# Adaptive-norm transformer block: latent attention, gated linear attention, convolutional gated FFN

A Trainium2 kernel in raw Bass, and a series of changes to it. Each change is traced through the code, then its result is given.

The sync engine streams weight units of 256 rows by 512 columns through the four slots of `raw`; the scalar engine rounds each into `w_hi`, the vector engine writes the remainder into `w_lo`, and the tensor engine multiplies the parts into the banks of `ps`. The engines run as separate programs in one block, and counting semaphores such as `lo_done`, `tile_ready`, `tile_half` and `tile_empty` order them, with thresholds computed from unit and tile numbers. In the FFN loop of 11 passes, part 0 brings four tiles through `conv_in` into `conv_a` and a gelu, and part 1 brings four through `conv_in` into the two slots of `conv_v`; the vector engine adds the remaining convolution taps, multiplies the two into `hid_f`, and the product is split into `hid[:, :, 0]` and `hid[:, :, 1]`. The last projection reads the 44 tiles of `hid` in four groups of 22 units. `gate_gain` prepares the gain `gg_f` from `gpost_f`, and the normalised result is added to `x1` and stored.

## The inputs

The reference program's inputs, by name, type and shape:

~~~text
x: float32 [1, 256, 2048]
c: float32 [1, 2048]
positions: int32 [1, 256]
w_ada: float32 [1, 2048, 12288]
b_ada: float32 [1, 12288]
g_pre_mix: float32 [1, 2048]
w_in: float32 [1, 2048, 11088]
g_q_lat: float32 [1, 512]
w_q_up: float32 [1, 512, 1536]
g_kv_lat: float32 [1, 256]
w_kv_up: float32 [1, 256, 2048]
w_gla_gate_up: float32 [1, 16, 1024]
b_gla_gate: float32 [1, 1024]
g_gla_out: float32 [1, 512]
w_branch_a: float32 [1, 1024, 2048]
w_branch_b: float32 [1, 2048, 2048]
w_mix_out: float32 [1, 2048, 2048]
g_post_mix: float32 [1, 2048]
g_pre_ffn: float32 [1, 2048]
w_ffn_up: float32 [1, 2048, 11264]
conv_w: float32 [1, 3, 11264]
conv_b: float32 [1, 11264]
w_ffn_down: float32 [1, 5632, 2048]
g_post_ffn: float32 [1, 2048]
~~~

## The kernel

This version passes the check below. Parts that the changes do not touch are left out, as marked.

~~~python
from contextlib import ExitStack
import numpy as np
import concourse.bass as bass
from concourse import mybir
P = 128
F32 = mybir.dt.float32
F32R = mybir.dt.float32r
I32 = mybir.dt.int32
U8 = mybir.dt.uint8
ALU = mybir.AluOpType
ACT = mybir.ActivationFunctionType
AX = mybir.AxisListType.X
D = 2048
S = 256
NT = S // P
H = 8
NOPE, ROPE, VD = 128, 64, 128
QR, KVR = 512, 256
GH = 4
DK, DV = D // 2 // GH, D // GH
GR = 16
TAU = 16.0
FF = 5632
KT = D // P
EPS = 1e-6
THETA = 10000.0
C_Q = 0
C_KV = C_Q + QR
C_KR = C_KV + KVR
C_GQ = C_KR + ROPE
C_GK = C_GQ + GH * DK
C_GV = C_GK + GH * DK
C_LR = C_GV + GH * DV
C_OG = C_LR + GR
C_GA = C_OG + GH * DV
C_GB = C_GA + D
UC = 512
AC = 1024
RING = 4
ADA_BLOCK = D // P * (D // AC)
MLA_SCALE = float(NOPE + ROPE) ** -0.5
GLA_SCALE = float(DK) ** -0.5
LEVELS = 9
V_BADA, V_C, V_GPRE = 0, 96, 112
V_GQ, V_GKV, V_BGLA, V_GOUT, V_GFFN, V_CB = 128, 132, 134, 142, 146, 162
V_CW = 256
V_END = V_CW + 3 * 2 * FF // P
GROUPS = ([("misc", 8, 4), ("qlat", 8, 4)] + [("gq", 8, 4)] * 2
# ... lines 49 to 52 left out
def starts(name):
    u = t = p = 0
    a = 2 * ADA_BLOCK
    for kind, nu, nt in GROUPS:
        if kind == name:
            return u, t, p, a
        u, t, p = u + nu, t + nt, p + nu // 2 - 1
        if nu in (4, 8) and a < 6 * ADA_BLOCK:
            a += nu // 2
    return u, t, p, a
UNITS = starts("end")[0]
FIRST_OF = {g[0]: starts(g[0]) for g in GROUPS}
def level_masks():
    j, i = np.arange(P)[:, None], np.arange(P)[None, :]
    out = [i == j]
    for lv in range(1, LEVELS - 1):
        h = 1 << (lv - 1)
        out.append((i // (2 * h) == j // (2 * h)) & (j % (2 * h) < h) & (i % (2 * h) >= h))
    return np.concatenate(out, axis=1).astype(np.int32)
def constants():
    ident = np.eye(P, dtype=np.float32)
    rot = np.zeros((P, P), np.float32)
    for b in (0, ROPE):
        for m in range(ROPE // 2):
            rot[b + m + ROPE // 2, b + m] = -1.0
            rot[b + m, b + m + ROPE // 2] = 1.0
    q, k = np.arange(P)[:, None], np.arange(P)[None, :]
    causal = np.where(k <= q, 0.0, -1e30).astype(np.float32)
    inv = 1.0 / (np.float32(THETA) ** (np.arange(0, ROPE, 2, dtype=np.float32) / np.float32(ROPE)))
    inv = np.tile(inv.astype(np.float32), 4)[:, None]
    return np.ascontiguousarray(np.concatenate([ident, rot, causal, inv], axis=1))
def build(nc, ap, out):
    (x, c, positions, w_ada, b_ada, g_pre_mix, w_in, g_q_lat, w_q_up, g_kv_lat, w_kv_up, w_gla_gate_up,
     b_gla_gate, g_gla_out, w_branch_a, w_branch_b, w_mix_out, g_post_mix, g_pre_ffn, w_ffn_up, conv_w,
     conv_b, w_ffn_down, g_post_ffn, const_f, const_m) = ap
    ctx = ExitStack()
    with ctx:
        def sb(name, shape, dt):
            return ctx.enter_context(nc.sbuf_tensor(name, shape, dt))
        def sem(name):
            return ctx.enter_context(nc.semaphore(name))
# ... lines 94 to 112 left out
        def at(kb, name, shape, dt, size_kb):
            words = 1
            for n in shape[1:]:
                words *= n
            assert words * 4 <= size_kb * 1024 and (kb + size_kb) * 1024 <= cap_kb, name
            with nc.sbuf_tensor(name + "_before", [P, max(kb, 0) * 256 + 8], F32):
                with nc.sbuf_tensor(name, shape, dt) as t:
                    pass
            return t
# ... lines 122 to 126 left out
        B = 16
# ... lines 128 to 136 left out
        xn_t = at(B + 48, "xn_t", [P, KT, S], F32, 16)
        h_f = at(B + 64, "h_f", [P, KT, S], F32, 16)
        junk = at(B + 80, "junk", [P, D], F32, 8)
        rows = at(B + 88, "rows", [P, 5, P], F32, 3)
        pos_i = at(B + 32, "pos_i", [P, S], I32, 1)
        pos_f = at(B + 33, "pos_f", [P, S], F32, 1)
        ang = at(B + 34, "ang", [P, S], F32, 1)
        turn = at(B + 35, "turn", [P, 2, S], F32, 2)
        red = at(B + 37, "red", [P, 2, S], F32, 2)
        masks_i = at(B + 39, "masks_i", [P, LEVELS - 1, P], I32, 4)
        lat = at(B + 48, "lat", [P, 6, S], F32, 6)
        lat_s = at(B + 54, "lat_s", [P, 6, 2, S], F32R, 12)
        lat_sq = at(B + 66, "lat_sq", [P, 6, S], F32, 6)
        q_rope_in = at(B + 72, "q_rope_in", [P, 4, S], F32, 4)
        rope_tmp = at(B + 76, "rope_tmp", [P, 2, S], F32, 2)
        lat_r = at(B + 78, "lat_r", [P, 2, S], F32, 2)
        q_nope = at(B + 96, "q_nope", [P, H, S], F32, 8)
        k_nope = at(B + 104, "k_nope", [P, H, S], F32, 8)
        v_mla = at(B + 112, "v_mla", [P, NT, H * VD], F32, 8)
# ... lines 156 to 184 left out
        h2t = at(B + 0, "h2t", [P, KT, 2, S], F32R, 32)
        hid = at(B + 32, "hid", [P, FF // P, 2, S], F32R, 88)
        f_tok = at(B + 0, "f_tok", [P, NT, D], F32, 16)
        gg_f = at(B + 16, "gg_f", [P, D], F32, 8)
        gpost_f = at(B + 24, "gpost_f", [P, D], F32, 8)
        junk_f = at(5, "junk_f", [P, UC], F32, 2)
        brow_f = at(13, "brow_f", [P, UC], F32, 2)
        ps = ctx.enter_context(nc.psum_tensor("ps", [P, 8, UC], F32))
        x_loaded, rows_loaded, const_loaded = sem("x_loaded"), sem("rows_loaded"), sem("const_loaded")
        gate_w_loaded, post_loaded, x_again_loaded = sem("gate_w_loaded"), sem("post_loaded"), sem("x_again_loaded")
        post_f_loaded, bias_f_loaded, stored = sem("post_f_loaded"), sem("bias_f_loaded"), sem("stored")
        raw_loaded = [sem(f"raw_loaded{r}") for r in range(RING)]
        ada_loaded = [sem(f"ada_loaded{r}") for r in range(RING)]
        hi_done, lo_done = sem("hi_done"), sem("lo_done")
        pairs_used = sem("pairs_used")
        tile_ready = sem("tile_ready")
        tile_half = sem("tile_half")
        tile_empty = sem("tile_empty")
        ada_used = sem("ada_used")
        acc_zero, acc_read = sem("acc_zero"), sem("acc_read")
# ... lines 205 to 235 left out
        def halves(t, h):
            v = t[:, :, :].rearrange("p d (b s h) -> p (d b) s h", s=2, h=h)
            return v[:, :, 0, :], v[:, :, 1, :]
        def spread(col, like):
            return col.to_broadcast(list(like.shape))
        class Steps:
            def __init__(self, eng, s):
                self.eng, self.s, self.n = eng, s, 0
            def mark(self, ins):
                ins.then_inc(self.s, 1)
                self.n = self.n + 1
            def wait(self):
                self.eng.wait_ge(self.s, self.n)
        block = ctx.enter_context(nc.Block())
        @block.sync
        def _(sp):
            def load_unit(u, r, src):
                if not isinstance(u, int) or u >= RING:
                    sp.wait_ge(lo_done, u - (RING - 1))
                sp.dma_start(raw[:, r], src).then_inc(raw_loaded[r], 16)
            def load_ada(a, r, src):
                if not isinstance(a, int) or a >= RING:
                    sp.wait_ge(ada_used, a - (RING - 1))
                sp.dma_start(ada[:, r], src).then_inc(ada_loaded[r], 16)
            def two_kt(w, row0, col0):
                return w[bass.ds(row0, 2 * P), bass.ds(col0, UC)].rearrange("(k p) n -> p k n", p=P)
            def ada_src(block_no, kt, half):
                return w_ada[bass.ds(kt * P, P), bass.ds(block_no * D + half * AC, AC)]
            def group(u0, nu, src, a0=None, a_block=None, a_kt=None, slot0=0):
                for j in range(nu):
                    load_unit(u0 + j, (slot0 + j) % RING, src(j))
                    if a0 is not None and j % 2 == 1:
                        n = j // 2
                        load_ada(a0 + n, n % RING, ada_src(a_block, a_kt + n // 2, n % 2))
            sp.dma_start(x_tok[:], x[0].rearrange("(t p) d -> p t d", p=P)).then_inc(x_loaded, 16)
            n_small = 0
            def small(dst, src):
                sp.dma_start(dst, src).then_inc(rows_loaded, 16)
            def as_rows(v):
                return v.rearrange("(r c) -> r c", c=P)
            for dst0, v in ((0, b_ada[0]), (96, c[0]), (112, g_pre_mix[0])):
                n = v.shape[0] // P
                small(rows[dst0:dst0 + n, 0, :], as_rows(v))
            for v0, v in ((V_GQ, g_q_lat[0]), (V_GKV, g_kv_lat[0]), (V_BGLA, b_gla_gate[0]), (V_GOUT, g_gla_out[0]),
                          (V_GFFN, g_pre_ffn[0]), (V_CB, conv_b[0])):
                n = v.shape[0] // P
                small(rows[v0 - P:v0 - P + n, 1, :], as_rows(v))
            cw = conv_w[0].rearrange("i (r c) -> (i r) c", c=P)
            for k in range(3):
                n = min(P, cw.shape[0] - k * P)
                small(rows[0:n, 2 + k, :], cw[k * P:k * P + n, :])
            sp.dma_start(fixed[:], const_f).then_inc(const_loaded, 16)
            sp.dma_start(masks_i[:, :, :].rearrange("p l n -> p (l n)"), const_m).then_inc(const_loaded, 16)
            sp.dma_start(pos_i[:], positions[0:1, :].to_broadcast([P, S])).then_inc(const_loaded, 16)
            for a in range(RING):
                load_ada(a, a, ada_src(0, a // 2, a % 2))
            with sp.Fori(1, KT // 2) as i:
                for r in range(RING):
                    load_ada(4 * i + r, r, ada_src(0, 2 * i + r // 2, r % 2))
            with sp.Fori(0, KT // 2) as i:
                for r in range(RING):
                    load_ada(ADA_BLOCK + 4 * i + r, r, ada_src(1, 2 * i + r // 2, r % 2))
# ... lines 298 to 316 left out
            for n in range(6):
# ... lines 318 to 320 left out
                for k in range(2):
                    if g < 2:
                        dst = raw[:, r, k, :].rearrange("p (h e) -> p h e", h=4)
                        sp.dma_start(dst, qv[:, 2 * j + k, 4 * g:4 * g + 4, 0:NOPE]).then_inc(raw_loaded[r], 8 * 2)
                    else:
                        dst = raw[:, r, k, :].rearrange("p (h e) -> p h e", h=H)
                        sp.dma_start(dst, qv[:, 2 * j + k, :, NOPE:NOPE + ROPE]).then_inc(raw_loaded[r], 8 * 2)
            u0 = FIRST_OF["kup"][0]
            kvv = w_kv_up.rearrange("(k p) (h e) -> p k h e", p=P, e=NOPE + VD)
# ... lines 330 to 339 left out
            with sp.Fori(0, 2) as g:
                group(u0 + 8 * g, 8, lambda j: two_kt(w_in, 256 * j, C_GK + UC * g), a0 + 4 * g, 3, 8 + 2 * g, s0)
            sp.wait_ge(tile_ready, FIRST_OF["gk"][1])
            sp.dma_start(w_gate[0:GR, :], w_gla_gate_up).then_inc(gate_w_loaded, 16)
            u0, _, _, a0 = FIRST_OF["gv"]
# ... lines 345 to 353 left out
            sp.wait_ge(og_psum, 8)
            sp.dma_start(gpost_m[:], g_post_mix[0:1, :].to_broadcast([P, D])).then_inc(post_loaded, 16)
            u0, _, _, a0 = FIRST_OF["ba"]
            with sp.Fori(0, 2) as g:
# ... lines 358 to 363 left out
            for b in range(4):
                c0 = 2 * D + b * UC
                sp.dma_start(brow_m[32 * b:32 * b + 1, :], b_ada[0:1, c0:c0 + UC]).then_inc(post_loaded, 16)
            u0, _, _, a0 = FIRST_OF["bb"]
            with sp.Fori(0, 4) as g:
                group(u0 + 8 * g, 8, lambda j: two_kt(w_branch_b, 256 * j, UC * g), a0 + 4 * g, 5, 2 * g, s0)
            sp.wait_ge(og_lo, 4)
            sp.dma_start(x_again[:], x[0].rearrange("(t p) d -> p t d", p=P)).then_inc(x_again_loaded, 16)
            u0, _, _, a0 = FIRST_OF["mix"]
            with sp.Fori(0, 4) as g:
                group(u0 + 8 * g, 8, lambda j: two_kt(w_mix_out, 256 * j, UC * g), a0 + 4 * g, 5, 8 + 2 * g, s0)
            u0 = FIRST_OF["ffn"][0]
            with sp.Fori(0, 11) as g:
                for part in range(2):
                    group(u0 + 16 * g + 8 * part, 8,
                          lambda j: two_kt(w_ffn_up, 256 * j, part * FF + UC * g), None, None, None, s0)
            for b in range(4):
                c0 = 5 * D + b * UC
                sp.dma_start(brow_f[32 * b:32 * b + 1, :], b_ada[0:1, c0:c0 + UC]).then_inc(bias_f_loaded, 16)
            u0, t0, _, _ = FIRST_OF["down"]
            for n in range(4):
                for j in range(22):
                    load_unit(u0 + 22 * n + j, (s0 + 22 * n + j) % RING, two_kt(w_ffn_down, 256 * j, UC * n))
                    if n == 0 and j == RING:
                        sp.wait_ge(tile_ready, t0)
                        sp.dma_start(gpost_f[:], g_post_ffn[0:1, :].to_broadcast([P, D])).then_inc(post_f_loaded, 16)
            for n in range(4):
                t, c0 = n // 2, (n % 2) * (D // 2)
                sp.wait_ge(out_ready, n + 1)
                sp.dma_start(out[0, t * P:(t + 1) * P, c0:c0 + D // 2], f_tok[:, t, c0:c0 + D // 2])\
                    .then_inc(stored, 16)
            sp.wait_ge(stored, 64)
        @block.tensor
        def _(pe):
            mm = nc.tensor.matmul
            def tile_free(t):
                if not isinstance(t, int) or t >= 4:
                    pe.wait_ge(tile_empty, t - 3)
            def feature_pair(u, t0, kt0, pairs, last, moving, slot, first):
                pe.wait_ge(lo_done, u + 2)
                for f in range(4):
# ... lines 405 to 416 left out
                    if last:
                        ins.then_inc(tile_ready, 1)
                if not last:
                    ins.then_inc(pairs_used, 1)
            def feature_group(u0, t0, nu, moving, slot, kt0=0):
                for j in range(0, nu, 2):
                    feature_pair(u0 + j, t0, kt0 + 2 * j, nu // 2, j == nu - 2, moving, (slot + j) % RING, j == 0)
            def token_group(u0, t0, nu, still, slot, bank0):
                for j in range(0, nu, 2):
                    first, last = j == 0, j == nu - 2
                    pe.wait_ge(lo_done, u0 + j + 2)
                    for t in range(NT):
                        if first:
                            tile_free(t0 + t)
                        o = ps[:, bank0 + t, :]
                        for i in range(2):
                            s = (slot + j + i) % RING
                            for k in range(2):
                                kt = 2 * (j + i) + k
                                tok = slice(t * P, (t + 1) * P)
                                start = first and i == 0 and k == 0
                                mm(o, still[:, kt, 0, tok], w_hi[:, s, k, :], start=start, stop=False)
                                mm(o, still[:, kt, 0, tok], w_lo[:, s, k, :], start=False, stop=False)
                                ins = mm(o, still[:, kt, 1, tok], w_hi[:, s, k, :], start=False,
                                         stop=last and i == 1 and k == 1)
                        if last:
                            ins.then_inc(tile_ready, 1)
                    if not last:
                        ins.then_inc(pairs_used, 1)
            def mod_columns(n_block, used):
                pe.wait_ge(ada_used, used)
                if n_block:
                    pe.wait_ge(mod_ready, n_block)
                for i in range(KT):
                    ins = mm(ps[:, 4, i:i + 1], acc[:, i * P:(i + 1) * P], ones[:, 0:1], start=True, stop=True)
                ins.then_inc(mod_psum, 1)
            pe.wait_ge(rows_loaded, 12 * 16)
            pe.wait_ge(const_loaded, 3 * 16)
            for k in range(5):
                n = (P, P - 6, P, P, V_END - V_CW - 2 * P)[k]
# ... lines 457 to 488 left out
            for n in range(8):
                f, s = n % 4, (u0 + n // 4) % RING
                tile_free(t0 + n)
                for k in range(2):
# ... lines 493 to 495 left out
                    ins = mm(ps[:, f, 0:S], w_lo[:, s, k, cols], lat_s[:, k, 0], start=False, stop=k == 1)
                ins.then_inc(tile_ready, 1)
            u0, t0, _, _ = FIRST_OF["vup"]
            pe.wait_ge(lo_done, u0 + 2)
            for n in range(4):
# ... lines 501 to 504 left out
                for k in range(2):
                    mm(ps[:, n, :], lat_s[:, k, 0, tok], w_hi[:, s, k, :], start=k == 0, stop=False)
                    mm(ps[:, n, :], lat_s[:, k, 0, tok], w_lo[:, s, k, :], start=False, stop=False)
                    ins = mm(ps[:, n, :], lat_s[:, k, 1, tok], w_hi[:, s, k, :], start=False, stop=k == 1)
                ins.then_inc(tile_ready, 1)
            def rope_rotate():
                pe.wait_ge(tile_empty, FIRST_OF["kup"][1])
                pe.wait_ge(lat_rms, 1)
                for i in range(4):
                    mm(ps[:, 4 + i // 2, (i % 2) * S:(i % 2 + 1) * S], rot[:], q_rope_in[:, i, :], start=True, stop=True)
                mm(ps[:, 6, 0:S], rot[:], k_rope_in[:], start=True, stop=True).then_inc(rot_ready, 1)
# ... lines 516 to 528 left out
            def transpose_probs(h):
                pe.wait_ge(probs_ready, h + 1)
                if h:
                    pe.wait_ge(pt_copied, h)
                for i in range(3):
                    ins = nc.tensor.transpose(ps[:, 5, i * P:(i + 1) * P], probs[:, h % 3, i * P:(i + 1) * P], ident[:])
                ins.then_inc(pt_ready, 1)
# ... lines 536 to 581 left out
            def gla_out(pr):
                if pr < 2:
                    pe.wait_ge(level_taken, LEVELS)
                    pe.wait_ge(tile_empty, FIRST_OF["og"][1])
                else:
# ... lines 587 to 596 left out
            def gla_norm_sum(hd):
                pe.wait_ge(og_squared, hd + 1)
                for i in range(4):
                    ins = mm(ps[:, 4 + hd // 2, (hd % 2) * S:(hd % 2 + 1) * S], ones[:], o_sq[:, i, :],
                             start=i == 0, stop=i == 3)
                ins.then_inc(og_summed, 1)
# ... lines 603 to 612 left out
            for g in range(4):
                for j in range(0, 8, 2):
                    first, last = j == 0, j == 6
                    pe.wait_ge(lo_done, u0 + 8 * g + j + 2)
                    for t in range(NT):
# ... lines 618 to 629 left out
                        if last:
                            ins.then_inc(tile_ready, 1)
                    if not last:
                        ins.then_inc(pairs_used, 1)
# ... lines 634 to 667 left out
            def gate_rows(used, brow):
                pe.wait_ge(ada_used, used)
                for b in range(4):
                    cols = slice(b * UC, (b + 1) * UC)
                    mm(ps[:, 4 + b, :], ones[:], acc[:, cols], start=True, stop=False)
                    row = slice(32 * b, 32 * b + 1)
                    ins = mm(ps[:, 4 + b, :], ones[row, :], brow[row, :], start=False, stop=True)
                ins.then_inc(gate_row, 1)
# ... lines 676 to 685 left out
            with pe.Fori(0, 2) as g:
                for n in range(2):
                    token_group(u0 + 16 * g + 8 * n, t0 + 4 * g + 2 * n, 8, merged, s0, 2 * n)
            pe.wait_ge(tile_empty, FIRST_OF["ffn"][1])
            pe.wait_ge(gg_ready, 1)
            pe.wait_ge(norm_1, 2)
            for b in range(8):
                for q in range(4):
                    kt, t = 2 * b + q // 2, q % 2
                    ins = nc.tensor.transpose(ps[:, b, q * P:(q + 1) * P], xn1[:, t, kt * P:(kt + 1) * P], ident[:])
                ins.then_inc(x1t_psum, 1)
            u0, t0, _, _ = FIRST_OF["ffn"]
            pe.wait_ge(h2_lo, 4)
            with pe.Fori(0, 11) as g:
                for part in range(2):
                    feature_group(u0 + 16 * g + 8 * part, t0 + 8 * g + 4 * part, 8, h2t, s0)
            pe.wait_ge(bias_f_loaded, 16 * 4)
            gate_rows(6 * ADA_BLOCK, brow_f)
            u0, t0, _, _ = FIRST_OF["down"]
            pe.wait_ge(hid_lo, FF // P)
            with pe.Fori(0, 2) as g:
                for n in range(2):
                    token_group(u0 + 44 * g + 22 * n, t0 + 4 * g + 2 * n, 22, hid, (s0 + 22 * n) % RING, 2 * n)
        @block.scalar
        def _(act):
            A = nc.scalar.activation
            own = Steps(act, act_step)
            def split(u, slot, loaded, free_sem, free_at):
                act.wait_ge(raw_loaded[slot], loaded)
                if free_sem is not None:
                    act.wait_ge(free_sem, free_at)
                A(w_hi[:, slot], raw[:, slot], ACT.Copy).then_inc(hi_done, 1)
            def loads(u):
                u_q, u_k = FIRST_OF["qup"][0], FIRST_OF["gk"][0]
                return 3 if u < 8 else 2 if u_q <= u < u_k else 1
            total = [0] * (UNITS + 1)
            for u in range(UNITS):
# ... lines 723 to 733 left out
            def half_tile(t, bank, scale=1.0):
                act.wait_ge(tile_ready, t + 1)
                if not isinstance(t, int) or t >= 2:
                    act.wait_ge(tile_empty, t - 1)
                A(cross[:, bank % 2], ps[:, bank, S:2 * S], ACT.Copy, scale=scale).then_inc(tile_half, 1)
# ... lines 739 to 746 left out
            A(vec[:, V_CW:UC], ps[:, 4, V_CW:UC], ACT.Copy)
            A(vec[:, UC:V_END], ps[:, 5, 0:V_END - UC], ACT.Copy).then_inc(vec_ready, 1)
            own.wait()
            A(c_act[:], vec[:, V_C:V_C + KT], ACT.Silu).then_inc(c_ready, 1)
            act.wait_ge(angle_ready, 1)
            A(cos_t[:], red[:, 0], ACT.Sin).then_inc(table_ready, 1)
# ... lines 753 to 798 left out
            for n in range(4):
                half, t = n // 2, n % 2
                act.wait_ge(tile_ready, t0 + n + 1)
                A(v_mla[:, t, half * UC + S:(half + 1) * UC], ps[:, n, S:UC], ACT.Copy).then_inc(tile_half, 1)
            def exps(h):
# ... lines 804 to 810 left out
            def copy_probs(h):
                act.wait_ge(pt_ready, h + 1)
                if h >= 2:
                    act.wait_ge(ctx_ready, h - 1)
                A(probs_t[:, h % 2], ps[:, 5, 0:3 * P], ACT.Copy).then_inc(pt_copied, 1)
            def context_hi(h):
                act.wait_ge(ctx_ready, h + 1)
                A(ot[:, h, 0], ps[:, 6, 0:S], ACT.Copy).then_inc(ctx_hi, 1)
# ... lines 819 to 827 left out
            def log_gate():
                act.wait_ge(gate_pre, 8)
                own.mark(A(dec[:], suf[:], ACT.Abs))
                own.wait()
                own.mark(A(dec[:], dec[:], ACT.Exp, scale=-1.0))
                own.wait()
                A(dec[:], dec[:], ACT.Ln, bias=ones[:, 0:1]).then_inc(gate_soft, 1)
# ... lines 835 to 854 left out
            for g in range(4):
# ... lines 856 to 865 left out
                for t in range(NT):
                    n = t0 + 2 * g + t
                    act.wait_ge(tile_ready, n + 1)
                    A(v_gla[:, t, g * UC + S:(g + 1) * UC], ps[:, n % 4, S:UC], ACT.Copy).then_inc(tile_half, 1)
            for g in range(4):
# ... lines 871 to 905 left out
            act.wait_ge(og_gated, 4)
            act.wait_ge(tile_ready, FIRST_OF["ba"][1])
            for q in range(4):
                A(og_s[:, 4 * q:4 * q + 4, 0], o_gla[:, 4 * q:4 * q + 4], ACT.Copy).then_inc(og_hi, 1)
# ... lines 910 to 917 left out
            with act.Fori(0, 4) as g:
# ... lines 919 to 922 left out
                act.wait_ge(merged_ready, g + 1)
                A(merged[:, bass.ds(4 * g, 4), 0], gate_b[:, bass.ds(4 * g, 4)], ACT.Copy).then_inc(merged_hi, 1)
            nc.scalar.preload_act_table(ACT.Sqrt)
            u0, t0, p0, _ = FIRST_OF["mix"]
            act.wait_ge(tile_empty, t0)
            act.wait_ge(merged_lo, 4)
            with act.Fori(0, 2) as g:
                for n in range(2):
                    for j in range(8):
                        split_at(u0 + 8 * n, j, t0 + 4 * g + 2 * n, p0 + 6 * g + 3 * n, g, nu=16)
                    for t in range(NT):
                        bank = 2 * n + t
                        act.wait_ge(tile_ready, t0 + 4 * g + bank + 1)
                        act.wait_ge(tile_half, t0 + 4 * g + bank)
                        A(junk_m[:, 0:UC], ps[:, bank, :], ACT.Square,
                          accum_out=stat[:, bass.ds(8 + 4 * t + 2 * g + n, 1)]).then_inc(tile_half, 1)
            act.wait_ge(sum_f, 1)
            A(stat[:, 18:20], stat[:, 16:18], ACT.Sqrt, bias=eps_t[:], scale=1.0 / D).then_inc(rms_y, 1)
# ... lines 941 to 959 left out
            with act.Fori(0, 11) as g:
                for part in range(2):
                    for j in range(8):
                        split_at(u0 + 8 * part, j, t0 + 8 * g + 4 * part, p0 + 6 * g + 3 * part, g, nu=16)
                    for f in range(6):
                        if f < 4:
                            half_tile(t0 + 8 * g + 4 * part + f, f)
                        if 0 <= f - 1 < 4:
                            n = f - 1
                            ft = part * (FF // P) + 4 * g + n
                            act.wait_ge(tile_empty, t0 + 8 * g + 4 * part + n + 1)
                            dst = conv_a[:, n] if part == 0 else conv_v[:, n % 2]
                            if part == 0 and n == 0:
                                act.wait_ge(hid_ready, 4 * g)
                            if part == 1 and n >= 2:
                                act.wait_ge(hid_ready, 4 * g + n - 1)
                            A(dst, conv_in[:, n, 2:S + 2], ACT.Identity,
                              bias=vec[:, bass.ds(V_CB + ft, 1)], scale=vec[:, bass.ds(V_CW + 2 * (2 * FF // P) + ft, 1)])\
                                .then_inc(conv_first, 1)
                        if 0 <= f - 2 < 4:
                            n = f - 2
                            if part == 0:
                                act.wait_ge(conv_done, 8 * g + n + 1)
                                A(conv_a[:, n], conv_a[:, n], ACT.Gelu_apprx_tanh).then_inc(gelu_done, 1)
                            else:
                                act.wait_ge(hid_ready, 4 * g + n + 1)
                                A(hid[:, bass.ds(4 * g + n, 1), 0].rearrange("p o t -> p (o t)"), hid_f[:, n % 2],
                                  ACT.Copy).then_inc(hid_hi, 1)
            nc.scalar.preload_act_table(ACT.Sqrt)
            u0, t0, p0, _ = FIRST_OF["down"]
            for g in range(2):
                for n in range(2):
                    for j in range(22):
                        split_at(u0 + 44 * g + 22 * n, j, t0 + 4 * g + 2 * n, p0 + 20 * g + 10 * n)
                    for t in range(NT):
                        bank = 2 * n + t
                        act.wait_ge(tile_ready, t0 + 4 * g + bank + 1)
                        act.wait_ge(tile_half, t0 + 4 * g + bank)
                        A(junk_f[:], ps[:, bank, :], ACT.Square,
# ... lines 999 to 1002 left out
        def _(dve):
            V = nc.vector
            own = Steps(dve, dve_step)
            def chain(ins):
                own.mark(ins)
                own.wait()
            def split(u, slot):
                dve.wait_ge(hi_done, u + 1)
                V.tensor_tensor(w_lo[:, slot], raw[:, slot], w_hi[:, slot].bitcast(F32), ALU.subtract)\
                    .then_inc(lo_done, 1)
            def clear_acc(n):
                if 1 <= n <= 4:
                    dve.wait_ge(mod_psum, n)
                if n == 5:
                    dve.wait_ge(gate_row, 1)
                V.memset(acc[:], 0.0).then_inc(acc_zero, 1)
                dve.wait_ge(acc_zero, n + 1)
            def ada_unit(a, slot, kt, half, loaded, guard=True):
                dve.wait_ge(ada_loaded[slot], loaded)
                if guard:
                    dve.wait_ge(ada_used, a - 1)
                part = acc[:, half * AC:(half + 1) * AC]
                V.scalar_tensor_tensor(part, ada[:, slot], c_act[:, bass.ds(kt, 1)], part, ALU.mult, ALU.add)\
                    .then_inc(ada_used, 1)
            def split_pairs(u0, nu, a=None, kt=None, g=None, per=8, extra=None):
                for j in range(nu):
                    u = u0 + 2 + j
                    if u < UNITS:
                        split(u if g is None else u + per * g, u % RING)
                    if j % 2 == 1:
                        if a is not None:
                            n = j // 2
                            av = a + n if g is None else a + n + (per // 2) * g
                            loaded = 16 * ((a + n) // RING + 1)
                            if g is not None:
                                loaded = loaded + 16 * (per // 2 // RING) * g
                            ada_unit(av, (a + n) % RING, kt + n // 2, n % 2, loaded)
                        if extra is not None:
                            extra()
            def sum_tile(t, bank, dst, scale=None):
                dve.wait_ge(tile_half, t + 1)
                if scale is None:
                    ins = V.tensor_tensor(dst, ps[:, bank, 0:S], cross[:, bank % 2], ALU.add)
                else:
                    ins = V.scalar_tensor_tensor(dst, ps[:, bank, 0:S], scale, cross[:, bank % 2], ALU.mult, ALU.add)
                ins.then_inc(tile_empty, 1)
            dve.wait_ge(const_loaded, 3 * 16)
            chain(V.tensor_copy(pos_f[:], pos_i[:]))
            chain(V.tensor_scalar(ang[:], pos_f[:], inv_freq[:, 0:1], None, ALU.mult))
            round_c = 12582912.0
            V.tensor_scalar(turn[:, 0], ang[:], float(0.5 / np.pi), 0.25, ALU.mult, ALU.add)
            chain(V.tensor_scalar(turn[:, 1], ang[:], float(0.5 / np.pi), None, ALU.mult))
            chain(V.tensor_scalar(turn[:], turn[:], round_c, None, ALU.add))
            chain(V.tensor_scalar(turn[:], turn[:], -round_c, None, ALU.add))
            for n in range(2):
                own.mark(V.scalar_tensor_tensor(red[:, n], turn[:, n], -6.28125, ang[:], ALU.mult, ALU.add))
            own.wait()
            for part in (-0.0019350051879882812, -3.019916050561733e-07):
                chain(V.scalar_tensor_tensor(red[:], turn[:], part, red[:], ALU.mult, ALU.add))
            chain(V.tensor_scalar(red[:, 0], red[:, 0], float(np.pi / 2), None, ALU.add))
            V.tensor_scalar(red[:], red[:], 3.1415925, -3.1415925, ALU.min, ALU.max).then_inc(angle_ready, 1)
            V.tensor_copy(masks[:], masks_i[:])
            dve.wait_ge(rms_x, 1)
            chain(V.reciprocal(stat[:, 2:4], stat[:, 2:4]))
            for t in range(NT):
                V.tensor_scalar(xn_tok[:, t], x_tok[:, t], stat[:, 2 + t:3 + t], None, ALU.mult).then_inc(norm_x, 1)
            dve.wait_ge(c_ready, 1)
            def take_mod(n, dst, base):
                dve.wait_ge(mod_psum, n + 1)
                return V.tensor_tensor(mod[:, dst], ps[:, 4, 0:KT], vec[:, base:base + KT], ALU.add)
            def one_plus_times(dst, gain):
                return V.scalar_tensor_tensor(mod[:, dst], mod[:, dst], 1.0, vec[:, gain:gain + KT], ALU.add, ALU.mult)
            for n in range(2):
                clear_acc(n)
# ... lines 1077 to 1160 left out
                def diagonal(v):
                    return v.rearrange("p (a b) -> p a b", b=2 * P)[:, :, 0:P]
# ... lines 1163 to 1168 left out
            def normalise(h):
                dve.wait_ge(exp_done, 2 * h + 2)
                k = h % 3
                chain(V.reciprocal(soft[:, k, 4:6], soft[:, k, 2:4]))
                V.tensor_scalar(probs[:, k, 0:P], probs[:, k, 0:P], soft[:, k, 4:5], None, ALU.mult)
                V.tensor_scalar(probs[:, k, P:3 * P], probs[:, k, P:3 * P], soft[:, k, 5:6], None, ALU.mult)\
                    .then_inc(probs_ready, 1)
            def context_lo(h):
                dve.wait_ge(ctx_hi, h + 1)
                V.tensor_tensor(ot[:, h, 1], ps[:, 6, 0:S], ot[:, h, 0].bitcast(F32), ALU.subtract).then_inc(ctx_lo, 1)
# ... lines 1179 to 1187 left out
            def gate_bias(n):
                dve.wait_ge(gate_psum, n + 1)
                for i in range(4):
                    ft = 4 * n + i
                    V.tensor_scalar(suf[:, ft], ps[:, 6 + i // 2, (i % 2) * S:(i % 2 + 1) * S],
                                    vec[:, V_BGLA + ft:V_BGLA + ft + 1], None, ALU.add).then_inc(gate_pre, 1)
            def log_decay():
                dve.wait_ge(gate_soft, 1)
# ... lines 1196 to 1201 left out
            def products(lv):
                h = 1 << (lv - 1)
                dve.wait_ge(dec_ready, lv)
                dve.wait_ge(level_ready, lv)
                V.tensor_tensor(halves(qk, h)[1], halves(q_gla, h)[1], halves(dec, h)[1], ALU.mult)
                V.tensor_tensor(halves(qk, h)[0], halves(k_gla, h)[0], halves(dec, h)[0], ALU.mult).then_inc(qk_ready, 1)
            def scan(lv):
                h = 1 << (lv - 1)
                p0, p1 = halves(pre, h)
                s0_, _ = halves(suf, h)
                chain(V.tensor_tensor(s0_, s0_, spread(p1[:, :, h - 1:h], s0_), ALU.add))
                V.tensor_tensor(p1, p1, spread(p0[:, :, h - 1:h], p1), ALU.add).then_inc(scan_ready, 1)
                dve.wait_ge(scan_ready, lv)
            def select(lv):
                dve.wait_ge(level_ready, lv + 1)
                def by_head(b):
                    return ps[:, b, :].rearrange("p (h n) -> p h n", h=GH)
# ... lines 1219 to 1271 left out
            u0, t0, _, a0 = FIRST_OF["ga"]
            def gate_loop(g_from, g_to, dst, u, t, a, kt0):
                with dve.Fori(g_from, g_to) as g:
                    split_pairs(u, 8, a, 2 * g + kt0, g)
                    for f in range(4):
                        sum_tile(t + 4 * g + f, f, dst(g, f))
            def column(buf, n):
                return buf[:, bass.ds(n, 1)].rearrange("p o t -> p (o t)")
# ... lines 1280 to 1314 left out
            own.wait()
            def gate_gain(n, dst, gpost):
                dve.wait_ge(gate_row, n + 1)
                for b in range(4):
                    cols = slice(b * UC, (b + 1) * UC)
                    ins = V.tensor_tensor(dst[:, cols], ps[:, 4 + b, :], gpost[:, cols], ALU.mult)
                ins.then_inc(gg_ready, 1)
# ... lines 1322 to 1360 left out
            dve.wait_ge(rms_1, 1)
            chain(V.reciprocal(stat[:, 6:8], stat[:, 6:8]))
            for t in range(NT):
                V.tensor_scalar(xn1[:, t], x1[:, t], stat[:, 6 + t:7 + t], None, ALU.mult).then_inc(norm_1, 1)
# ... lines 1365 to 1368 left out
                    ins = V.tensor_scalar(h2_f[:, kt], ps[:, b, k * S:(k + 1) * S], mod[:, 4, kt:kt + 1],
                                          mod[:, 3, kt:kt + 1], ALU.mult, ALU.add)
                ins.then_inc(h2_ready, 1)
            for q in range(4):
                dve.wait_ge(h2_hi, q + 1)
                ks = slice(4 * q, 4 * q + 4)
                V.tensor_tensor(h2t[:, ks, 1], h2_f[:, ks], h2t[:, ks, 0].bitcast(F32), ALU.subtract).then_inc(h2_lo, 1)
            dve.wait_ge(ada_used, 6 * ADA_BLOCK)
            chain(V.memset(conv_in[:, :, 0:2], 0.0))
            u0, t0, _, _ = FIRST_OF["ffn"]
            n0 = own.n
            with dve.Fori(0, FF // UC) as g:
                own.n = n0 + 8 * g
                for part in range(2):
                    split_pairs(u0 + 8 * part, 8, g=g, per=16)
                    for f in range(7 if part else 5):
                        if f < 4:
                            if part or f == 0:
                                dve.wait_ge(conv_done, 8 * g + (f + 1 if part else 0))
                            sum_tile(t0 + 8 * g + 4 * part + f, f, conv_in[:, f, 2:S + 2])
                        if 0 <= f - 1 < 4:
                            n = f - 1
                            ft = part * (FF // P) + 4 * g + n
                            dve.wait_ge(conv_first, 8 * g + 4 * part + n + 1)
                            dst = conv_a[:, n] if part == 0 else conv_v[:, n % 2]
                            chain(V.scalar_tensor_tensor(dst, conv_in[:, n, 1:S + 1],
                                                         vec[:, bass.ds(V_CW + 2 * FF // P + ft, 1)], dst,
                                                         ALU.mult, ALU.add))
                            V.scalar_tensor_tensor(dst, conv_in[:, n, 0:S], vec[:, bass.ds(V_CW + ft, 1)], dst,
                                                   ALU.mult, ALU.add).then_inc(conv_done, 1)
                        if part and 0 <= f - 2 < 4:
                            n = f - 2
                            dve.wait_ge(gelu_done, 4 * g + n + 1)
                            dve.wait_ge(hid_lo, 4 * g + max(n - 1, 0))
                            dve.wait_ge(conv_done, 8 * g + 4 + n + 1)
                            V.tensor_tensor(hid_f[:, n % 2], conv_a[:, n], conv_v[:, n % 2], ALU.mult)\
                                .then_inc(hid_ready, 1)
                        if part and 0 <= f - 3 < 4:
                            n = f - 3
                            dve.wait_ge(hid_hi, 4 * g + n + 1)
                            V.tensor_tensor(column(hid[:, :, 1], 4 * g + n), hid_f[:, n % 2],
                                            column(hid[:, :, 0], 4 * g + n).bitcast(F32), ALU.subtract)\
                                .then_inc(hid_lo, 1)
            own.n = n0 + 8 * (FF // UC)
            u0, t0, _, _ = FIRST_OF["down"]
            for g in range(2):
                for n in range(2):
                    split_pairs(u0 + 44 * g + 22 * n, 2)
                    if g == 0 and n == 0:
                        dve.wait_ge(post_f_loaded, 16)
                        gate_gain(1, gg_f, gpost_f)
                    split_pairs(u0 + 44 * g + 22 * n + 2, 20)
                    for t in range(NT):
                        bank = 2 * n + t
                        dve.wait_ge(tile_half, t0 + 4 * g + bank + 1)
                        cols = slice((2 * g + n) * UC, (2 * g + n + 1) * UC)
                        V.tensor_tensor(f_tok[:, t, cols], ps[:, bank, :], gg_f[:, cols], ALU.mult)\
                            .then_inc(tile_empty, 1)
            V.tensor_reduce(stat[:, 20:22], stat[:, 8:16].rearrange("p (t n) -> p t n", t=2), AX, ALU.add)\
                .then_inc(sum_f, 1)
            dve.wait_ge(rms_f, 1)
            chain(V.reciprocal(stat[:, 22:24], stat[:, 22:24]))
            dve.wait_ge(tile_empty, FIRST_OF["down"][1] + 8)
            for n in range(4):
                t, c0 = n // 2, (n % 2) * (D // 2)
                part = f_tok[:, t, c0:c0 + D // 2]
                V.scalar_tensor_tensor(part, part, stat[:, 22 + t:23 + t], x1[:, t, c0:c0 + D // 2], ALU.mult, ALU.add)\
                    .then_inc(out_ready, 1)
        @block.gpsimd
        def _(pool):
            nc.gpsimd.memset(eps_t[:], EPS).then_inc(setup_done, 1)
            nc.gpsimd.memset(ones[:], 1.0).then_inc(setup_done, 1)
def kernel(**inputs):
# ... lines 1442 to 1451 left out
    for n, a in arrays.items():
        t = nc.dram_tensor(n, a.shape, mybir.dt.from_np(a.dtype), kind="ExternalInput").ap()
        args.append(t[0] if n[3:].startswith("w_") else t)
    out = nc.dram_tensor("out", (1, S, D), F32, kind="ExternalOutput").ap()
# ... lines 1456 to 1459 left out
~~~

## The check

Each version is built for the chip and then run in the instruction-level simulator with its race detector on. The run must end, and the outputs must be finite and agree with the reference within bounds. A version can fail by a data race (a PSUM bank conflict among them), a semaphore race, a deadlock, NaN or inf, wrong values, a read of memory that it has not written, or a refusal by the build. The simulator fills memory that was never written with NaN and refuses most reads of bytes that still belong to an earlier tile.

## Change 1, to the kernel above

~~~diff
--- before.py
+++ after.py
@@ -68,7 +68,7 @@
     for lv in range(1, LEVELS - 1):
         h = 1 << (lv - 1)
         out.append((i // (2 * h) == j // (2 * h)) & (j % (2 * h) < h) & (i % (2 * h) >= h))
-    return np.concatenate(out, axis=1).astype(np.int32)
+    return np.concatenate(out, axis=1).astype(np.uint8)
 def constants():
     ident = np.eye(P, dtype=np.float32)
     rot = np.zeros((P, P), np.float32)
@@ -143,7 +143,6 @@
         ang = at(B + 34, "ang", [P, S], F32, 1)
         turn = at(B + 35, "turn", [P, 2, S], F32, 2)
         red = at(B + 37, "red", [P, 2, S], F32, 2)
-        masks_i = at(B + 39, "masks_i", [P, LEVELS - 1, P], I32, 4)
         lat = at(B + 48, "lat", [P, 6, S], F32, 6)
         lat_s = at(B + 54, "lat_s", [P, 6, 2, S], F32R, 12)
         lat_sq = at(B + 66, "lat_sq", [P, 6, S], F32, 6)
@@ -192,7 +191,7 @@
         ps = ctx.enter_context(nc.psum_tensor("ps", [P, 8, UC], F32))
         x_loaded, rows_loaded, const_loaded = sem("x_loaded"), sem("rows_loaded"), sem("const_loaded")
         gate_w_loaded, post_loaded, x_again_loaded = sem("gate_w_loaded"), sem("post_loaded"), sem("x_again_loaded")
-        post_f_loaded, bias_f_loaded, stored = sem("post_f_loaded"), sem("bias_f_loaded"), sem("stored")
+        post_f_loaded, stored = sem("post_f_loaded"), sem("stored")
         raw_loaded = [sem(f"raw_loaded{r}") for r in range(RING)]
         ada_loaded = [sem(f"ada_loaded{r}") for r in range(RING)]
         hi_done, lo_done = sem("hi_done"), sem("lo_done")
@@ -285,7 +284,7 @@
                 n = min(P, cw.shape[0] - k * P)
                 small(rows[0:n, 2 + k, :], cw[k * P:k * P + n, :])
             sp.dma_start(fixed[:], const_f).then_inc(const_loaded, 16)
-            sp.dma_start(masks_i[:, :, :].rearrange("p l n -> p (l n)"), const_m).then_inc(const_loaded, 16)
+            sp.dma_start(masks[:, :, :].rearrange("p l n -> p (l n)"), const_m).then_inc(const_loaded, 16)
             sp.dma_start(pos_i[:], positions[0:1, :].to_broadcast([P, S])).then_inc(const_loaded, 16)
             for a in range(RING):
                 load_ada(a, a, ada_src(0, a // 2, a % 2))
@@ -379,14 +378,13 @@
                           lambda j: two_kt(w_ffn_up, 256 * j, part * FF + UC * g), None, None, None, s0)
             for b in range(4):
                 c0 = 5 * D + b * UC
-                sp.dma_start(brow_f[32 * b:32 * b + 1, :], b_ada[0:1, c0:c0 + UC]).then_inc(bias_f_loaded, 16)
+                sp.dma_start(brow_f[32 * b:32 * b + 1, :], b_ada[0:1, c0:c0 + UC]).then_inc(post_f_loaded, 16)
             u0, t0, _, _ = FIRST_OF["down"]
             for n in range(4):
-                for j in range(22):
-                    load_unit(u0 + 22 * n + j, (s0 + 22 * n + j) % RING, two_kt(w_ffn_down, 256 * j, UC * n))
-                    if n == 0 and j == RING:
-                        sp.wait_ge(tile_ready, t0)
-                        sp.dma_start(gpost_f[:], g_post_ffn[0:1, :].to_broadcast([P, D])).then_inc(post_f_loaded, 16)
+                group(u0 + 22 * n, 22, lambda j: two_kt(w_ffn_down, 256 * j, UC * n), slot0=s0 + 22 * n)
+                if n == 0:
+                    sp.wait_ge(tile_ready, t0)
+                    sp.dma_start(gpost_f[:], g_post_ffn[0:1, :].to_broadcast([P, D])).then_inc(post_f_loaded, 16)
             for n in range(4):
                 t, c0 = n // 2, (n % 2) * (D // 2)
                 sp.wait_ge(out_ready, n + 1)
@@ -699,7 +697,7 @@
             with pe.Fori(0, 11) as g:
                 for part in range(2):
                     feature_group(u0 + 16 * g + 8 * part, t0 + 8 * g + 4 * part, 8, h2t, s0)
-            pe.wait_ge(bias_f_loaded, 16 * 4)
+            pe.wait_ge(post_f_loaded, 16 * 4)
             gate_rows(6 * ADA_BLOCK, brow_f)
             u0, t0, _, _ = FIRST_OF["down"]
             pe.wait_ge(hid_lo, FF // P)
@@ -1061,7 +1059,6 @@
                 chain(V.scalar_tensor_tensor(red[:], turn[:], part, red[:], ALU.mult, ALU.add))
             chain(V.tensor_scalar(red[:, 0], red[:, 0], float(np.pi / 2), None, ALU.add))
             V.tensor_scalar(red[:], red[:], 3.1415925, -3.1415925, ALU.min, ALU.max).then_inc(angle_ready, 1)
-            V.tensor_copy(masks[:], masks_i[:])
             dve.wait_ge(rms_x, 1)
             chain(V.reciprocal(stat[:, 2:4], stat[:, 2:4]))
             for t in range(NT):
@@ -1399,7 +1396,6 @@
                         if part and 0 <= f - 2 < 4:
                             n = f - 2
                             dve.wait_ge(gelu_done, 4 * g + n + 1)
-                            dve.wait_ge(hid_lo, 4 * g + max(n - 1, 0))
                             dve.wait_ge(conv_done, 8 * g + 4 + n + 1)
                             V.tensor_tensor(hid_f[:, n % 2], conv_a[:, n], conv_v[:, n % 2], ALU.mult)\
                                 .then_inc(hid_ready, 1)
@@ -1410,14 +1406,12 @@
                                             column(hid[:, :, 0], 4 * g + n).bitcast(F32), ALU.subtract)\
                                 .then_inc(hid_lo, 1)
             own.n = n0 + 8 * (FF // UC)
+            dve.wait_ge(post_f_loaded, 16 * 5)
+            gate_gain(1, gg_f, gpost_f)
             u0, t0, _, _ = FIRST_OF["down"]
             for g in range(2):
                 for n in range(2):
-                    split_pairs(u0 + 44 * g + 22 * n, 2)
-                    if g == 0 and n == 0:
-                        dve.wait_ge(post_f_loaded, 16)
-                        gate_gain(1, gg_f, gpost_f)
-                    split_pairs(u0 + 44 * g + 22 * n + 2, 20)
+                    split_pairs(u0 + 44 * g + 22 * n, 22)
                     for t in range(NT):
                         bank = 2 * n + t
                         dve.wait_ge(tile_half, t0 + 4 * g + bank + 1)
~~~

The change loads masks directly as uint8, counts the brow_f loads on post_f_loaded, issues the gpost_f load after 22 units, runs gate_gain before the last projection's remaining splits, and removes a wait on hid_lo. Two things are to be checked: whether the gpost_f load can be issued without splits that follow the vector engine's wait on post_f_loaded, and whether hid_f[:, n % 2] is fully read before its rewrite.

`split_pairs` splits units `u0 + 2 + j`, so the FFN loop ends with two units of the last projection split and `lo_done` at `u0 + 2`. `load_unit` makes unit `u` wait for `u - 3`: units up to `u0 + 5` load, and `u0 + 6` needs the split of `u0 + 2`. That split now follows `dve.wait_ge(post_f_loaded, 16 * 5)`, whose fifth load, `gpost_f`, stands behind unit `u0 + 21`. The load cannot be issued, but this circle lies after the FFN loop.

Inside the loop, at `f = 4` of part 1, the vector engine issues the second tap of tile 3, the product of tile 2, then the subtraction of tile 1, which reads `hid_f[:, 1]`. At `f = 5` the product of tile 3 rewrites `hid_f[:, 1]`. Its wait for `conv_done` at `8 * g + 8` is met by that tap, two instructions before the subtraction, and `gelu_done` counts scalar work. The Trainium skill's VectorE page calls the DRAIN no data-visibility fence. The write of `hid_f` is unordered against that read, in the first pass, before the circle can close.

Verdict: it fails with a data race.

Result: the version failed with a data race.

~~~text
RaceCondition: Single-core race (core 0)
WRITE(hid_f) without proper synchronization with prior op READ(hid_f) which is DVE instruction #941, but this WRITE is only synchronized with DVE instructions through #939.
Prior Instruction I-10111 : DVE TensorTensor out=[dt.float32r@hid_set:R[DVE_tmp_10122][[22528, 128], [1, 256]]] in=[dt.float32@hid_f_set+256:[[512, 128], [1, 256]], dt.float32@hid_set:R[DVE_tmp_10116][[22528, 128], [1, 256]]] op=AluOpType.subtract  update:S[hid_lo]++1
Current Instruction I-10128 : DVE TensorTensor wait:S[conv_done]>=R[DVE_tmp_10085] out=[dt.float32@hid_f_set+256:[[512, 128], [1, 256]]] in=[dt.float32@conv_a_set+768:[[1024, 128], [1, 256]], dt.float32@conv_v_set+256:[[512, 128], [1, 256]]] op=AluOpType.mult  update:S[hid_ready]++1
~~~

## Change 2, to the kernel above

~~~diff
--- before.py
+++ after.py
@@ -702,7 +702,7 @@
             pe.wait_ge(bias_f_loaded, 16 * 4)
             gate_rows(6 * ADA_BLOCK, brow_f)
             u0, t0, _, _ = FIRST_OF["down"]
-            pe.wait_ge(hid_lo, FF // P)
+            pe.wait_ge(hid_lo, FF // P + 1)
             with pe.Fori(0, 2) as g:
                 for n in range(2):
                     token_group(u0 + 44 * g + 22 * n, t0 + 4 * g + 2 * n, 22, hid, (s0 + 22 * n) % RING, 2 * n)
@@ -970,19 +970,19 @@
                             act.wait_ge(tile_empty, t0 + 8 * g + 4 * part + n + 1)
                             dst = conv_a[:, n] if part == 0 else conv_v[:, n % 2]
                             if part == 0 and n == 0:
-                                act.wait_ge(hid_ready, 4 * g)
+                                act.wait_ge(hid_ready, 4 * g + 1)
                             if part == 1 and n >= 2:
-                                act.wait_ge(hid_ready, 4 * g + n - 1)
+                                act.wait_ge(hid_ready, 4 * g + n)
                             A(dst, conv_in[:, n, 2:S + 2], ACT.Identity,
                               bias=vec[:, bass.ds(V_CB + ft, 1)], scale=vec[:, bass.ds(V_CW + 2 * (2 * FF // P) + ft, 1)])\
                                 .then_inc(conv_first, 1)
                         if 0 <= f - 2 < 4:
                             n = f - 2
                             if part == 0:
-                                act.wait_ge(conv_done, 8 * g + n + 1)
+                                act.wait_ge(conv_done, 8 * g + n + 2)
                                 A(conv_a[:, n], conv_a[:, n], ACT.Gelu_apprx_tanh).then_inc(gelu_done, 1)
                             else:
-                                act.wait_ge(hid_ready, 4 * g + n + 1)
+                                act.wait_ge(hid_ready, 4 * g + n + 2)
                                 A(hid[:, bass.ds(4 * g + n, 1), 0].rearrange("p o t -> p (o t)"), hid_f[:, n % 2],
                                   ACT.Copy).then_inc(hid_hi, 1)
             nc.scalar.preload_act_table(ACT.Sqrt)
@@ -1375,6 +1375,9 @@
                 V.tensor_tensor(h2t[:, ks, 1], h2_f[:, ks], h2t[:, ks, 0].bitcast(F32), ALU.subtract).then_inc(h2_lo, 1)
             dve.wait_ge(ada_used, 6 * ADA_BLOCK)
             chain(V.memset(conv_in[:, :, 0:2], 0.0))
+            for n, s in enumerate((conv_done, hid_ready, hid_lo)):
+                V.memset(hid_f[:, 0, n:n + 1], 0.0).then_inc(s, 1)
+            dve.wait_ge(hid_lo, 1)
             u0, t0, _, _ = FIRST_OF["ffn"]
             n0 = own.n
             with dve.Fori(0, FF // UC) as g:
@@ -1384,7 +1387,7 @@
                     for f in range(7 if part else 5):
                         if f < 4:
                             if part or f == 0:
-                                dve.wait_ge(conv_done, 8 * g + (f + 1 if part else 0))
+                                dve.wait_ge(conv_done, 8 * g + (f + 2 if part else 1))
                             sum_tile(t0 + 8 * g + 4 * part + f, f, conv_in[:, f, 2:S + 2])
                         if 0 <= f - 1 < 4:
                             n = f - 1
@@ -1399,8 +1402,8 @@
                         if part and 0 <= f - 2 < 4:
                             n = f - 2
                             dve.wait_ge(gelu_done, 4 * g + n + 1)
-                            dve.wait_ge(hid_lo, 4 * g + max(n - 1, 0))
-                            dve.wait_ge(conv_done, 8 * g + 4 + n + 1)
+                            dve.wait_ge(hid_lo, 4 * g + max(n, 1))
+                            dve.wait_ge(conv_done, 8 * g + 4 + n + 2)
                             V.tensor_tensor(hid_f[:, n % 2], conv_a[:, n], conv_v[:, n % 2], ALU.mult)\
                                 .then_inc(hid_ready, 1)
                         if part and 0 <= f - 3 < 4:
~~~

The change adds three one-column memsets of hid_f that increment conv_done, hid_ready and hid_lo once each before the FFN loop, and raises the thresholds of waits on them by one. Two things are to be checked: whether every wait on these three semaphores still stands for the same finished work, and whether the memset columns of hid_f are free then and ordered before the first product.

Each of the three memsets adds one increment ahead of all others. `conv_done` is awaited before the gelu (`8 * g + n + 2`), before `sum_tile` (`8 * g` plus `f + 2` or 1) and before the product (`8 * g + 4 + n + 2`). `hid_ready` is awaited at `4 * g + 1`, `4 * g + n` and `4 * g + n + 2`. `hid_lo` is awaited at `4 * g + max(n, 1)`, which is `max(n - 1, 0)` plus one, and at `FF // P + 1`, or 45 for 44 subtractions. Each threshold is one higher, so each stands for the same tap, product or subtraction.

The memsets touch columns 0 to 2 of slot 0. The tiles still read afterwards, among them `h2t`, `vec`, `raw` and `x1`, are also read in later passes or after the loop, while `hid_f` holds products, so they lie apart from it. Earlier vector work has ended by the `chain` on `conv_in`, and the scalar reads of `h2_f` by the `h2_hi` waits. `dve.wait_ge(hid_lo, 1)` is met only by the third memset on a strict FIFO queue, so the first product follows all three and overwrites their columns.

Verdict: it passes the check.

Result: the version passed the check.

## Change 3, on top of change 2

~~~diff
--- before.py
+++ after.py
@@ -970,9 +970,9 @@
                             act.wait_ge(tile_empty, t0 + 8 * g + 4 * part + n + 1)
                             dst = conv_a[:, n] if part == 0 else conv_v[:, n % 2]
                             if part == 0 and n == 0:
-                                act.wait_ge(hid_ready, 4 * g + 1)
+                                act.wait_ge(hid_ready, 4 * g)
                             if part == 1 and n >= 2:
-                                act.wait_ge(hid_ready, 4 * g + n)
+                                act.wait_ge(hid_ready, 4 * g + n - 1)
                             A(dst, conv_in[:, n, 2:S + 2], ACT.Identity,
                               bias=vec[:, bass.ds(V_CB + ft, 1)], scale=vec[:, bass.ds(V_CW + 2 * (2 * FF // P) + ft, 1)])\
                                 .then_inc(conv_first, 1)
~~~

The change lowers by one the two thresholds on hid_ready that the scalar engine awaits before ACT.Identity writes conv_a and conv_v, leaving the added first increment in place. Two things are to be checked: whether the previous pass's products have finished reading conv_a before it is rewritten, and whether the product of tile n - 2 has finished reading conv_v[:, n % 2] before that slot is rewritten.

In part 0 the scalar engine now awaits `hid_ready` at `4 * g`, which is the memset and `4 * g - 1` products, so the previous pass's product of tile 3 is not counted. That product reads `conv_a[:, 3]`. Earlier on the same scalar program, at `f = 5` of the previous pass's part 1, the `ACT.Copy` of tile 3 waited for `4 * (g - 1) + 3 + 2`, which is `4 * g + 1`: the memset and all `4 * g` products. The engine cannot reach the new pass before that, so all four reads of `conv_a` are complete. In pass 0 there are no earlier products.

In part 1, for `n` of 2 and 3, the wait at `4 * g + n - 1` counts products only through tile `n - 3`. The write of `conv_v[:, n % 2]` comes at `f = n + 1`. At `f = n` the scalar engine had already waited for `hid_ready` at `4 * g + n` before the `ACT.Copy` of tile `n - 2`. That count is the memset, `4 * g` earlier products and tiles 0 to `n - 2`, so the product that read the slot is complete.

Verdict: it passes the check.

Result: the version passed the check.

## Change 4, on top of change 2

~~~diff
--- before.py
+++ after.py
@@ -1387,7 +1387,7 @@
                     for f in range(7 if part else 5):
                         if f < 4:
                             if part or f == 0:
-                                dve.wait_ge(conv_done, 8 * g + (f + 2 if part else 1))
+                                dve.wait_ge(conv_done, 8 * g + (f + 1 if part else 0))
                             sum_tile(t0 + 8 * g + 4 * part + f, f, conv_in[:, f, 2:S + 2])
                         if 0 <= f - 1 < 4:
                             n = f - 1
~~~

The change lowers by one the conv_done threshold that the vector engine awaits before sum_tile writes conv_in, leaving the added first increment in place. Two things are to be checked: whether the taps of part 0 have finished reading conv_in[:, f] before part 1 rewrites it, and whether the one wait at f == 0 of part 0 leaves all four slots free of the previous pass's reads.

In part 1 the vector engine now awaits `conv_done` at `8 * g + f + 1`: the memset, `8 * g` earlier taps and the taps of tiles 0 to `f - 1`. The second tap of tile `f`, which reads `conv_in[:, f, 0:S]`, is not counted. `sum_tile` itself waits for `tile_half` of its part 1 tile, and the scalar engine issues that `half_tile` after its whole part 0. The last step there is the gelu of tile 3, which waits for `conv_done` at `8 * g + 3 + 2`: the memset, `8 * g` taps and all four of part 0. So every `conv_in[:, f]` has been read before part 1 rewrites it.

At `f == 0` of part 0 the wait at `8 * g` counts the memset and `8 * g - 1` taps, leaving out tile 3 of the previous pass's part 1. The vector engine's product of that tile had waited for `conv_done` at `8 * (g - 1) + 4 + 3 + 2`, or `8 * g + 1`: the memset and all `8 * g` taps. The scalar reads were covered by the `conv_first` wait before each tap. All four slots are free; in pass 0 no taps precede.

Verdict: it passes the check.

Result: the version passed the check.

## Change 5, on top of change 2

~~~diff
--- before.py
+++ after.py
@@ -702,7 +702,7 @@
             pe.wait_ge(bias_f_loaded, 16 * 4)
             gate_rows(6 * ADA_BLOCK, brow_f)
             u0, t0, _, _ = FIRST_OF["down"]
-            pe.wait_ge(hid_lo, FF // P + 1)
+            pe.wait_ge(hid_lo, FF // P)
             with pe.Fori(0, 2) as g:
                 for n in range(2):
                     token_group(u0 + 44 * g + 22 * n, t0 + 4 * g + 2 * n, 22, hid, (s0 + 22 * n) % RING, 2 * n)
~~~

The change lowers by one the hid_lo threshold that the tensor engine awaits before the last projection, leaving the added first increment in place. Two things are to be checked: whether the first pairs of token_group read only tiles of hid that FF // P counts of hid_lo cover, and whether the last tile's subtraction into hid[:, :, 1] has finished before the pair that reads it.

`FF // P` is 44, and `hid_lo` receives one count from the memset and one from each of 44 subtractions, in tile order. A count of 44 therefore covers tiles 0 to 42 and leaves out tile 43. `token_group` reads `kt = 2 * (j + i) + k`, so the pair at `j = 0` reads tiles 0 to 3, and the pairs up to `j = 18` read tiles 0 to 39. All of these are covered, and the scalar half of each tile too, because its subtraction waited for `hid_hi`.

Tile 43 is first read by the pair at `j = 20`, which reads tiles 40 to 43 after `pe.wait_ge(lo_done, u0 + j + 2)`, here `u0 + 22`. That count includes the split of unit `u0 + 21`. The FFN loop leaves only units `u0` and `u0 + 1` split; every later split is issued after the loop, hence after the subtraction of tile 43. The Trainium skill's PSUM page calls the VectorE queue strict FIFO, so once that split has incremented `lo_done` the subtraction is complete, and the last pair reads finished data.

Verdict: it passes the check.

Result: the version passed the check.
